# A change to a kernel

A Trainium2 kernel in raw Bass. Each change is traced through the code before it is run; then its result is given, and at the end why.

## The inputs

From the reference program:

~~~python
D_MODEL = 1024
BATCH = 1
SEQ = 512
DEPTH = 2
DEC_BATCH = 8
DEC_SEQ = 1
PAST_LEN = 1024
PAGE_SIZE = 128
N_A_LAYERS = DEPTH // 2
N_B_LAYERS = DEPTH - N_A_LAYERS
RET_HEADS = 4
RET_DK = D_MODEL // RET_HEADS
RET_DV = 2 * RET_DK
RET_CHUNK = 128
ROPE_BASE = 10000.0
DIFF_HEADS = 8
DIFF_DH = D_MODEL // (2 * DIFF_HEADS)
DIFF_W = DIFF_HEADS * 2 * DIFF_DH
Q_BLOCK = 128
REL_BUCKETS = 32
REL_MAX_DIST = 128
FFN_DIM = 2816
LN_EPS = 1e-5
DEEPNORM_ALPHA = (2.0 * DEPTH) ** 0.25
DEEPNORM_BETA = (8.0 * DEPTH) ** -0.25
kernel_name = "yoco_retention_diffattn_decoder_step"
_drawn_inputs = setup_inputs
def setup_inputs(seed: int = 0) -> dict:
    key = jax.random.key(seed)
    ks = jax.random.split(key, 20)
    f32 = jnp.float32
    n_pages = PAST_LEN // PAGE_SIZE
    n_used = DEC_BATCH * n_pages
    n_pool = n_used + n_used // 4
    def nrm(k, shape, scale):
        return jax.random.normal(k, shape, f32) * scale
    perm = jax.random.permutation(ks[5], n_pool)[:n_used]
    return {
        "x_prompt": nrm(ks[0], (BATCH, SEQ, D_MODEL), 1.0),
        "x_sample": nrm(ks[1], (DEC_BATCH, DEC_SEQ, D_MODEL), 1.0),
        "state_ret": nrm(ks[2], (N_A_LAYERS, DEC_BATCH, RET_HEADS, RET_DK, RET_DV), 0.5),
        "cache_k": nrm(ks[3], (n_pool, PAGE_SIZE, DIFF_HEADS, 2 * DIFF_DH), 1.0),
        "cache_v": nrm(ks[4], (n_pool, PAGE_SIZE, DIFF_HEADS, 2 * DIFF_DH), 1.0),
        "page_table": perm.reshape(DEC_BATCH, n_pages).astype(jnp.int32),
        "ln_g": 1.0 + nrm(ks[6], (DEPTH, 3, D_MODEL), 0.02),
        "ln_b": nrm(ks[7], (DEPTH, 3, D_MODEL), 0.02),
        "ffn_w_in": nrm(ks[8], (DEPTH, 2, D_MODEL, 2 * FFN_DIM), D_MODEL ** -0.5),
        "ffn_w_out": nrm(ks[9], (DEPTH, 2, FFN_DIM, D_MODEL), DEEPNORM_BETA * FFN_DIM ** -0.5),
        "ret_w_in": nrm(ks[10], (N_A_LAYERS, D_MODEL, 2 * RET_HEADS * RET_DK + 2 * RET_HEADS * RET_DV), D_MODEL ** -0.5),
        "ret_w_out": nrm(ks[11], (N_A_LAYERS, RET_HEADS * RET_DV, D_MODEL), DEEPNORM_BETA * (RET_HEADS * RET_DV) ** -0.5),
        "w_kv": nrm(ks[12], (D_MODEL, 2 * DIFF_W), D_MODEL ** -0.5),
        "diff_w_q": nrm(ks[13], (N_B_LAYERS, D_MODEL, DIFF_W), D_MODEL ** -0.5),
        "diff_w_o": nrm(ks[14], (N_B_LAYERS, DIFF_W, D_MODEL), DEEPNORM_BETA * DIFF_W ** -0.5),
        "diff_lambda": nrm(ks[15], (N_B_LAYERS, 4, DIFF_DH), 0.1),
        "diff_subln_g": 1.0 + nrm(ks[16], (N_B_LAYERS, 2 * DIFF_DH), 0.02),
        "rel_bias": nrm(ks[17], (REL_BUCKETS, DIFF_HEADS), 0.5),
    }
def setup_inputs(seed=0):
    import zlib
    import numpy as np
    out = dict(_drawn_inputs(seed))
    spreads = {}
    factors = {'diff_subln_g': 65.531}
    for name, (base, spread) in spreads.items():
        noise = np.random.default_rng([zlib.crc32(name.encode()), seed]).standard_normal(out[name].shape)
        drawn = base * np.exp(spread * noise) if base else spread * noise
        out[name] = __import__('jax').numpy.asarray(drawn.astype(out[name].dtype))
    for name, factor in factors.items():
        out[name] = (out[name] * factor).astype(out[name].dtype)
    return out
~~~

## The kernel

This version passes the check below. Parts that the changes do not touch are left out, as marked.

~~~python
import math
from contextlib import ExitStack
import numpy as np
import concourse.bass as bass
from concourse import mybir
F32 = mybir.dt.float32
F32R = mybir.dt.float32r
I32 = mybir.dt.int32
ACT = mybir.ActivationFunctionType
ALU = mybir.AluOpType
AX = mybir.AxisListType
P = 128
D = 1024
SEQ = 512
DEC = 8
T = SEQ + DEC
HALF = T // 2
KT = D // P
# ... lines 19 to 21 left out
PAST = 1024
PAGE = 128
NPG = PAST // PAGE
RH = 4
DK = D // RH
DV = 2 * DK
DH = 64
NH = 8
TB = SEQ // P
BUCKETS = 32
EPS = 1e-5
# ... lines 33 to 38 stand in the diff
LINE = 640
STAGES = [("in0", 22), ("out0", 12), ("ret_in", 24), ("ret_out", 8), ("in1", 22), ("out1", 12),
          ("in2", 22), ("out2", 12), ("q", 4), ("kv", 8), ("o", 4), ("in3", 22), ("out3", 12)]
UB, UNITS = {}, 0
for _name, _nu in STAGES:
    UB[_name] = UNITS
# ... lines 45 to 51 stand in the diff
        base = [(nc.sbuf_base + 31) // 32 * 32]
        def at(name, shape, dt, off):
            return nc.alloc_sbuf_tensor_at(name, shape, dt, offset=off)
        def size(shape):
            return int(np.prod(shape[1:])) * 4
        def new(name, shape, dt=F32):
            off = base[0]
            base[0] += (size(shape) + 31) // 32 * 32
            return at(name, shape, dt, off)
        def sem(name):
            return ctx.enter_context(nc.semaphore(name))
# ... lines 63 to 67 left out
        off_hh = base[0]
# ... lines 69 to 72 left out
        X = new("X", [P, KT, T])
        off_ft = base[0]
        SG = new("SG", [P, 2, T])
        HF = new("HF", [P, 2, T])
        IDN = new("IDN", [P, P])
        ONES = new("ONES", [P, P])
# ... lines 79 to 96 stand in the diff
        LPR = at("LPR", [P, 2, DH], F32, off_hh + 13376)
        VBC = at("VBC", [P, DEC, DV], F32, off_hh)
        VT = at("VT", [P, 4, T], F32, off_hh + 16384)
# ... lines 100 to 107 left out
        RK = at("RK", [P, 2, T], F32, off_x + 4160)
# ... lines 109 to 116 left out
        QT = at("QT", [P, NH, T], F32, off_hh)
        KTT = at("KTT", [P, NH, T], F32, off_hh + 16640)
        WT = at("WT", [P, 1280], F32, off_hh + 33280)
        STRIP = at("STRIP", [P, 2, SEQ], F32, off_hh + 41472)
        OF = at("OF", [P, NH, T], F32, off_hl)
        o = off_hl + 16640
        VTOK = at("VTOK", [P, TB, D], F32, o)
        SS = [at("SS0", [P, 2, SEQ], F32, o + 16384), at("SS1", [P, 2, SEQ], F32, off_sp + 4928)]
        QHD = [at("QHD0", [P, SEQ], F32, o + 22528), at("QHD1", [P, SEQ], F32, off_ft + 6208)]
        KHD = [at("KHD0", [P, SEQ], F32, o + 20480), at("KHD1", [P, SEQ], F32, off_hh + 38400)]
# ... lines 127 to 141 stand in the diff
        raw_loaded = [sem("raw_loaded0"), sem("raw_loaded1")]
        hi_ready = sem("hi_ready")
# ... lines 144 to 160 left out
        xl_ready = sem("xl_ready")
        x_loaded = sem("x_loaded")
        const_loaded = sem("const_loaded")
        ones_ready = sem("ones_ready")
# ... lines 165 to 172 stand in the diff
        rope_step = sem("rope_step")
# ... lines 174 to 207 left out
        og_lo = sem("og_lo")
# ... lines 209 to 216 stand in the diff
        dvt_ready = sem("dvt_ready")
        v8d_done = sem("v8d_done")
        v8d_ready = sem("v8d_ready")
        v_out = sem("v_out")
        head_copied = sem("head_copied")
# ... lines 222 to 230 left out
        wt_ready = sem("wt_ready")
        pv_done = sem("pv_done")
        of_ready = sem("of_ready")
# ... lines 234 to 255 stand in the diff
        on_ln = sem("on_ln")
# ... lines 257 to 271 left out
        def _(sp):
# ... lines 273 to 303 left out
            for r in range(2):
# ... lines 305 to 311 stand in the diff
                    sp.wait_ge(page_used[s], b * 2 + pg // 4)
                    page = sp.value_load(PTAB[0:1, bass.ds(b * NPG + pg, 1)], min_val=0,
# ... lines 314 to 316 left out
            with sp.Fori(0, DEC) as b:
                for pg in range(NPG):
                    s = pg % 4
                    sp.wait_ge(page_used[s], b * 2 + (16 + pg // 4))
# ... lines 321 to 328 left out
        def _(pool):
            pool.memset(ONES[:, :], 1.0).then_inc(ones_ready, 1)
# ... lines 331 to 337 stand in the diff
            pool.wait_ge(line_sb, 1)
            pool.dma_start(bias_rep.rearrange("h (p c) -> h p c", p=P),
                           LN8[:, :].unsqueeze(1).to_broadcast([NH, P, LINE])).then_inc(line_out, 16)
# ... lines 341 to 344 left out
            for h in range(RH):
                pool.wait_ge(sn_ready, h * 16)
                pool.wait_ge(x_ready, KT)
                pool.wait_ge(xl_ready, KT * 2)
                pool.dma_start(RT[:, :], ret_tab[bass.ds(h, 1)].rearrange("a p c -> (a p) c")
                               ).then_inc(rt_loaded, 16)
                for b in range(DEC):
# ... lines 352 to 371 left out
                    if b >= 1:
                        pool.wait_ge(sn_ready, h * 16 + 2 * b)
                        pool.dma_start(state_s[b - 1, bass.ds(h, 1)].rearrange("a p t e -> (a p) t e"),
                                       SB[:, 1 - s, :, :]).then_inc(s_out[1 - s], 16)
                pool.wait_ge(sn_ready, h * 16 + 16)
# ... lines 377 to 383 stand in the diff
                pool.dma_start(k_t[:, bass.ds(i * 2, 2), :], KTT[:, bass.ds(i * 2, 2), :]).then_inc(k_out, 16)
            pool.wait_ge(dvt_ready, 8 * TB // 2)
            for j in range(TB):
                pool.dma_start(v_p[j], VTOK[:, j, :]).then_inc(v_out, 16)
            pool.wait_ge(v8d_ready, 8)
# ... lines 389 to 395 stand in the diff
                pool.tensor_copy(QHD[r][:, :], QT[:, h, 0:SEQ]).then_inc(head_copied, 1)
                pool.tensor_copy(KHD[r][:, :], KTT[:, h, 0:SEQ]).then_inc(head_copied, 1)
                pool.tensor_copy(VHD[r][:, :, :], VTOK[:, :, h * P:(h + 1) * P]).then_inc(head_copied, 1)
# ... lines 399 to 404 stand in the diff
                pool.wait_ge(strip_loaded[r], 16 * (NH // 2))
# ... lines 406 to 408 left out
            pool.wait_ge(v_out, 16 * (TB + 1))
# ... lines 410 to 412 left out
        def _(pe):
# ... lines 414 to 463 left out
            def layer_norm(n):
                pe.wait_ge(acc_ready, KT * (n + 1))
# ... lines 466 to 469 left out
                for d in range(KT):
                    pe.wait_ge(sq_ready, KT * n + d + 1)
# ... lines 472 to 477 left out
            for h in range(2):
# ... lines 479 to 487 stand in the diff
            with pe.Fori(0, RH) as h:
# ... lines 489 to 566 left out
            for c in range(2):
                pe.wait_ge(k_ready[c], 4)
            with pe.Fori(0, 2) as i:
                for r in range(2):
                    unit(i * 2 + (UB["kv"] + 4 + r), r, UK, 0, XH, XL, True, True, (vs_ready, i * 2 + r))
                    for c in range(2):
                        pe.wait_ge(vs_ready[c], i * 2 + (r + 1))
                        pe.wait_ge(dvt_ready, i * 8 + 4 * r + 2 * c)
                        for jb in range(TB):
                            mm = pe.transpose(PS[:, 4 + jb // 2, (jb % 2) * P:(jb % 2 + 1) * P],
                                              VS[:, c, jb * P:(jb + 1) * P], IDN[:, :])
                            if jb % 2:
# ... lines 579 to 585 stand in the diff
                kw = (qb + 1) * P
                if qb == 0:
                    pe.wait_ge(head_copied, i * 6 + (12 * part + 3 * r + 3))
                pe.wait_ge(ss_ready, i * 16 + (32 * part + 2 * max(n - 1, 0)))
                for m in range(2):
                    mm = pe.matmul(PS[:, (4, 2)[n % 2] + m, 0:kw], QHD[r][m * DH:(m + 1) * DH, qb * P:(qb + 1) * P],
# ... lines 592 to 617 stand in the diff
                    scores(i, part, 0)
                    for n in range(2 * TB):
                        r, qb = n // TB, n % TB
                        if n + 1 < 2 * TB:
                            scores(i, part, n + 1)
                        pages(i, r, qb // 2, range(4 * (qb % 2), 4 * (qb % 2) + 4))
                        pe.wait_ge(ww_ready, i * 8 + (16 * part + n + 1))
                        pe.wait_ge(wt_ready, i * 8 + (16 * part + n))
                        for kb in range(qb + 1):
                            mm = pe.transpose(PS[:, 6, kb * P:(kb + 1) * P], SS[n % 2][:, 0, kb * P:(kb + 1) * P],
                                              IDN[:, :])
                        mm.then_inc(wtr_done, 1)
                        if qb == TB - 1:
                            pe.wait_ge(wt_ready, i * 8 + (16 * part + n + 1))
                            pe.wait_ge(of_ready, i * 2 + (4 * part + r))
                            for q in range(TB):
                                for kb in range(q + 1):
                                    mm = pe.matmul(PS[:, 7, q * P:(q + 1) * P], VHD[r][:, kb, :],
# ... lines 636 to 660 stand in the diff
                pe.wait_ge(on_sq, d + 1)
# ... lines 662 to 673 left out
        def _(act):
# ... lines 675 to 700 left out
            def layer_norm(n):
# ... lines 702 to 707 left out
                act.activation(halves(RS[:, :]), PS[:, 6:8, 0:HALF], ACT.Ln, bias=EPS_LN, scale=1.0 / D).then_inc(ln_step, 1)
                act.wait_ge(ln_step, n + 1)
                act.activation(RS[:, :], RS[:, :], ACT.Exp, scale=-0.5).then_inc(rs_ready, 1)
                for d in range(KT):
                    act.wait_ge(scaled, KT * n + d + 1)
                    act.activation(XH[:, d, :], X[:, d, :], ACT.Identity, bias=LNB[:, n, d:d + 1]).then_inc(xh_ready, 1)
                    act.wait_ge(xh_ready, KT * (n + 1) + d + 1)
                    act.activation(X[:, d, :], X[:, d, :], ACT.Identity, bias=LNB[:, n, d:d + 1]).then_inc(x_ready, 1)
            act.wait_ge(x_loaded, 16)
            for d in range(KT):
                act.activation(XH[:, d, :], X[:, d, :], ACT.Copy).then_inc(xh_ready, 1)
            ahead(0, 0, True)
            ahead(0, 1, True)
# ... lines 721 to 727 stand in the diff
            with act.Fori(0, RH) as h:
                for j in range(6):
                    for c in range(2):
                        act.wait_ge(half_done, h * 12 + (4 * ub + 2 * j + c + 1))
                        if j < 2:
                            act.wait_ge(rope_step, h * 12 + 6 * j)
                            act.wait_ge(rn_sqm, h * 4)
                            a = act.activation(halves(RX[:, c, :]), tile_ps(c), ACT.Copy,
                                               scale=1.0 if j == 0 else DK ** -0.5)
# ... lines 737 to 767 left out
                for b in range(DEC):
                    for t in range(2):
                        act.wait_ge(sn_ready, h * 16 + max(0, 2 * b + t - 1))
                        act.activation(TMP[:, t, :], VBC[:, b, :], ACT.Copy,
                                       scale=RK[:, t, SEQ + b:SEQ + b + 1]).then_inc(kv_ready, 1)
# ... lines 773 to 825 left out
            def exps(i, part, n):
# ... lines 827 to 829 left out
                for m in range(2):
                    act.activation(SS[n % 2][:, m, 0:kw], SS[n % 2][:, m, 0:kw], ACT.Exp, bias=ST[:, o + m:o + m + 1],
                                   accum_out=ST[:, o + 2 + m:o + 3 + m]).then_inc(ex_ready, 1)
            def heads(part):
                with act.Fori(0, NH // 4) as i:
                    exps(i, part, 0)
                    for n in range(2 * TB):
                        r, qb = n // TB, n % TB
                        if n + 1 < 2 * TB:
                            exps(i, part, n + 1)
                        act.wait_ge(wtr_done, i * 8 + (16 * part + n + 1))
                        if qb == 0:
                            act.wait_ge(pv_done, i * 2 + (4 * part + r))
                        act.activation(WT[:, turned_at(qb):turned_at(qb + 1)], PS[:, 6, 0:(qb + 1) * P], ACT.Copy
                                       ).then_inc(wt_ready, 1)
                        if qb == TB - 1:
                            act.wait_ge(pv_done, i * 2 + (4 * part + r + 1))
# ... lines 847 to 856 stand in the diff
                act.activation(halves(RSN[:, d, :]), PS[:, (6, 4)[d % 2]:(6, 4)[d % 2] + 2, 0:HALF], ACT.Ln, bias=EPS_1,
                               scale=1.0 / (2 * DH)).then_inc(on_ln, 1)
            for d in range(NH + 1):
                if d < NH:
                    act.wait_ge(on_ln, d + 1)
                    act.activation(RSN[:, d, :], RSN[:, d, :], ACT.Exp, scale=-0.5).then_inc(on_rs, 1)
                if d >= 1:
                    act.wait_ge(on_mul, d)
                    act.activation(HH[:, d - 1, :], OF[:, d - 1, :], ACT.Copy).then_inc(on_hi, 1)
# ... lines 866 to 873 left out
        def _(dve):
# ... lines 875 to 949 left out
            for d in range(KT):
                dve.wait_ge(xh_ready, d + 1)
                dve.tensor_tensor(XL[:, d, :], X[:, d, :], XH[:, d, :].bitcast(F32), ALU.subtract).then_inc(xl_ready, 1)
# ... lines 953 to 955 left out
            dve.tensor_tensor(LPR[:, :, :], LV[:, 0:4:2, :], LV[:, 1:4:2, :], ALU.mult).then_inc(lam_step, 1)
            dve.wait_ge(lam_step, 1)
            dve.tensor_reduce(DOT, LPR[:, :, :], AX.X, ALU.add).then_inc(lam_step, 1)
            dve.wait_ge(lam_exp, 1)
            dve.tensor_tensor(NLAM, EXPD[:, 1:2], EXPD[:, 0:1], ALU.subtract).then_inc(lam_step, 1)
            dve.wait_ge(lam_step, 3)
            dve.tensor_scalar(NLAM, NLAM, -LAMBDA_INIT, None, ALU.add).then_inc(lam_step, 1)
            dve.tensor_scalar(SUBG, SUBG, 1.0 - LAMBDA_INIT, None, ALU.mult).then_inc(lam_step, 1)
# ... lines 964 to 974 stand in the diff
            with dve.Fori(0, RH) as h:
# ... lines 976 to 1041 left out
            layer_norm(3)
            uq, uk = UB["q"] // 2, UB["kv"] // 2
# ... lines 1044 to 1055 stand in the diff
            with dve.Fori(0, 2) as i:
                for r in range(2):
                    for c in range(2):
                        n = 2 * r + c
                        dve.wait_ge(vs_ready[c], i * 2 + (r + 1))
                        dve.tensor_copy(VN[:, bass.ds(i * 4 + n, 1), :].rearrange("p a c -> p (a c)"),
                                        VS[:, c, SEQ:T]).then_inc(vn_ready, 1)
                        for g in range(2):
                            dve.wait_ge(dvt_done, i * 8 + (2 * n + g + 1))
                            dve.tensor_copy(VTOK[:, 2 * g:2 * g + 2, bass.ds(i * 512 + n * P, P)],
                                            PS[:, 4 + g, 0:2 * P].rearrange("p (j e) -> p j e", j=2)
                                            ).then_inc(dvt_ready, 1)
# ... lines 1068 to 1073 stand in the diff
                kw = (qb + 1) * P
                j0 = SEQ - kw
                ss = SS[n % 2]
                if qb == 0:
                    dve.wait_ge(strip_loaded[r], i * 16 + (32 * part + 16))
                dve.wait_ge(sc_done, i * 8 + (16 * part + n + 1))
                dve.wait_ge(wtr_done, i * 8 + (16 * part + max(n - 1, 0)))
                for m in range(2):
                    dve.scalar_tensor_tensor(ss[:, m, 0:kw], PS[:, (4, 2)[n % 2] + m, 0:kw], DH ** -0.5,
                                             STRIP[:, r, j0:j0 + kw], ALU.mult, ALU.add).then_inc(ss_ready, 1)
                dve.wait_ge(ss_ready, i * 16 + (32 * part + 2 * n + 2))
                dve.tensor_reduce(ST[:, 8 * (n % 2):8 * (n % 2) + 2], ss[:, :, 0:kw], AX.X, ALU.max, negate=True
                                  ).then_inc(mx_ready, 1)
            def weights(i, part, n):
# ... lines 1088 to 1090 left out
                dve.wait_ge(ex_ready, i * 16 + (32 * part + 2 * n + 2))
                dve.reciprocal(ST[:, o + 4:o + 6], ST[:, o + 2:o + 4]).then_inc(rc_ready, 1)
                dve.wait_ge(rc_ready, i * 16 + (32 * part + 2 * n + 1))
                dve.tensor_tensor(ST[:, o + 6:o + 7], ST[:, o + 5:o + 6], NLAM, ALU.mult).then_inc(rc_ready, 1)
                dve.tensor_scalar(ss[:, 0, 0:kw], ss[:, 0, 0:kw], ST[:, o + 4:o + 5], None, ALU.mult
                                  ).then_inc(s0n_ready, 1)
                dve.wait_ge(rc_ready, i * 16 + (32 * part + 2 * n + 2))
# ... lines 1098 to 1179 stand in the diff
                dve.tensor_tensor(SG[:, d % 2, :], OF[:, d, :], OF[:, d, :], ALU.mult).then_inc(on_sq, 1)
            for d in range(NH + 1):
# ... lines 1182 to 1200 left out
def shape_tables():
    f = np.float32
    identity = np.eye(P, dtype=f)
    half = DK // 2
    inv = f(10000.0) ** (-np.arange(half, dtype=f) / f(half))
    pos = np.concatenate([np.arange(SEQ), np.full(DEC, PAST)]).astype(f)
    ang = (inv[:, None] * pos[None, :]).astype(f).astype(np.float64)
    rope = np.stack([np.cos(ang), np.sin(ang)]).astype(f)
    gamma = 1.0 - 2.0 ** (-5.0 - np.arange(RH, dtype=np.float64))
    ret = np.zeros((RH, P, T), f)
    d = np.arange(SEQ)[None, :] - np.arange(P)[:, None]
    tok = np.arange(TB)[None, :] * P + np.arange(P)[:, None]
    for h in range(RH):
        ret[h, :, :SEQ] = np.where(d >= 0, gamma[h] ** np.maximum(d, 0), 0.0)
        ret[h, :, SEQ:SEQ + TB] = gamma[h] ** (SEQ - 1 - tok)
        ret[h, :, SEQ + TB] = gamma[h]
    def bucket(n):
        n = np.maximum(n, 0)
        exact = BUCKETS // 2
        nf = np.maximum(n, 1).astype(f)
        large = exact + (np.log(nf / f(exact)) / f(math.log(128 / exact)) * f(BUCKETS - exact)).astype(np.int32)
        return np.where(n < exact, n, np.minimum(large, BUCKETS - 1))
# ... lines 1223 to 1232 stand in the diff
    from concourse.bass_utils import run_bass_kernel_spmd
    def tiles(w):
        w = np.asarray(w)
# ... lines 1236 to 1238 left out
    w_in = np.stack([tiles(w).reshape(2, FFN // UC, P, KT, UC).swapaxes(0, 1) for w in ffn_in])
    w_out = np.stack([tiles(w) for w in np.asarray(ffn_w_out).reshape(4, FFN, D)])
    r = tiles(np.asarray(ret_w_in)[0])
# ... lines 1242 to 1248 stand in the diff
        "w_out": w_out.reshape(16, P, FT, UC),
        "w_ret_in": r.reshape(24, P, KT, UC),
        "w_ret_out": tiles(np.asarray(ret_w_out)[0]),
# ... lines 1252 to 1258 left out
        "cache_v": np.asarray(cache_v).reshape(n_pool, PAGE, D),
        "pages": np.asarray(page_table).reshape(1, DEC * NPG),
        "lam_vecs": np.broadcast_to(np.asarray(diff_lambda)[0], (P, 4, DH)),
# ... lines 1262 to 1268 stand in the diff
    args = {k: nc.dram_tensor(k, v.shape, mybir.dt.from_np(v.dtype), kind="ExternalInput").ap()
# ... lines 1270 to 1285 left out
~~~

## The check

Each version is built for the chip and then run in the instruction-level simulator with its race detector on. The run must end, and the outputs must be finite and agree with the reference within bounds. A version can fail by a data race, a semaphore race, a deadlock, NaN or inf, wrong values, a read of memory that it has not written, or a refusal by the build. The simulator fills memory that was never written with NaN and refuses most reads of bytes that still belong to an earlier tile.

## Change 1, to the kernel above

~~~diff
--- before.py
+++ after.py
@@ -33,6 +33,7 @@
 ALPHA = (2.0 * DEPTH) ** 0.25
 LAMBDA_INIT = 0.8 - 0.6 * math.exp(-0.3)
 MASKED = -1e30
+PAIRS = DEC * NH
 UC = 256
 UK = 8
 USZ = UK * UC
@@ -45,7 +46,7 @@
     UNITS += _nu
 def trunk_kernel(nc, x_t, w_in, w_out, w_ret_in, w_ret_out, w_q, w_kv, w_o, ln_g, ln_b, state,
                  cache_kt, cache_v, pages, lam_vecs, subln_g, rel_bias,
-                 identity, rope, ret_tab, onehot_line, line_mask, onehot_past,
+                 identity, rope, ret_tab, onehot_line, line_mask, onehot_past, rel_rows, row_tab,
                  y_t, state_p, state_s, k_t, v_p, v_s, bias_rep, v_rows):
     ctx = ExitStack()
     with ctx:
@@ -79,18 +80,17 @@
         LNG = new("LNG", [P, 6, KT])
         LNB = new("LNB", [P, 6, KT])
         COL = new("COL", [P, 16])
-        BD = new("BD", [P, NPG, NH, 2])
-        BN = new("BN", [P, NH, 2])
+        ROWS = new("ROWS", [P, 2 * PAIRS + 2 + NH])
         PTAB = new("PTAB", [1, DEC * NPG], I32)
         off_sp = base[0]
-        EPS_LN, EPS_1, SUBG, NLAM, LAMW = (COL[:, i:i + 1] for i in range(5))
+        EPS_LN, EPS_1, SUBG, NLAM, SIGN = (COL[:, i:i + 1] for i in range(5))
+        NMAX, NMAX1, SHIFT, SUM, OWN_EXP, TOTAL = (COL[:, i:i + 1] for i in range(10, 16))
         DOT, EXPD = COL[:, 6:8], COL[:, 8:10]
         SQ = SG
         RS = at("RS", [P, T], F32, off_ft + 2 * T * 4)
         ACC = at("ACC", [P, T], F32, off_ft + 3 * T * 4)
         OHL = at("OHL", [BUCKETS, LINE], F32, off_hh)
         LMASK = at("LMASK", [NH, LINE], F32, off_hh + 2560)
-        OHP = at("OHP", [BUCKETS, NPG + 1, P], F32, off_hh + 5120)
         RB = at("RB", [BUCKETS, NH], F32, off_hh + 9728)
         LN8 = at("LN8", [NH, LINE], F32, off_hh + 9792)
         LV = at("LV", [P, 4, DH], F32, off_hh + 12352)
@@ -127,15 +127,22 @@
         VHD = [at("VHD0", [P, TB, P], F32, o + 26624), at("VHD1", [P, TB, P], F32, o + 24576)]
         RSN = at("RSN", [P, NH, T], F32, off_hh + 16640)
         PG = at("PG", [P, 4, D], F32, off_x)
-        SCA = at("SCA", [P, DEC, NPG, 2 * NH], F32, off_sp)
-        QB = at("QB", [P, DEC, NH, 2], F32, off_sp + 4096)
+        SCA = at("SCA", [P, PAST], F32, off_sp)
+        OHP = at("OHP", [BUCKETS, PAST], F32, off_sp)
+        RBX = at("RBX", [BUCKETS, P], F32, off_sp + 4096)
         VN = at("VN", [P, NH, DEC], F32, off_sp + 4608)
         ST = at("ST", [P, 16], F32, off_sp + 4864)
         V8D = at("V8D", [DEC, D], F32, off_sp + 4928)
         VS = at("VS", [P, 2, T], F32, off_ft)
-        small = [at(f"DS{i}", [P, P], F32, off_ft + 512 * i) for i in range(8)]
-        M1, DG, PRD, SN, MB, SUMS, RC, WN = small
-        WD = at("WD", [P, DEC, NPG, NH], F32, off_ft + 4160)
+        QP = at("QP", [P, NH, P], F32, off_ft)
+        WP = at("WP", [P, 2, NPG, PAIRS], F32, off_ft)
+        WD = at("WD", [P, NPG, PAIRS], F32, off_ft + 4160)
+        o = off_sp + 4928 + 4096
+        PRD = at("PRD", [P, PAIRS, 2], F32, o)
+        OVR = at("OVR", [PAIRS, P], F32, o)
+        COMB = at("COMB", [P, PAIRS], F32, o + 512)
+        COMB_OWN = at("COMB_OWN", [P, PAIRS], F32, o + 768)
+        OWN = at("OWN", [P, NH, DEC], F32, o + 1024)
         end = max(off_sp + 8256 + DV * 4, off_sp + 4928 + D * 4)
         assert end <= nc.sbuf_usable_end, end - nc.sbuf_usable_end
         PS = ctx.enter_context(nc.psum_tensor("PS", [P, 8, 512], F32))
@@ -165,8 +172,6 @@
         line_mm = sem("line_mm")
         line_sb = sem("line_sb")
         line_out = sem("line_out")
-        bd_mm = sem("bd_mm")
-        bd_ready = sem("bd_ready")
         lam_step = sem("lam_step")
         lam_exp = sem("lam_exp")
         rope_in = [sem("rope_in0"), sem("rope_in1")]
@@ -209,8 +214,11 @@
         q_ready = [sem("q_ready0"), sem("q_ready1")]
         k_ready = [sem("k_ready0"), sem("k_ready1")]
         k_out = sem("k_out")
-        qb_zero = sem("qb_zero")
-        qb_ready = sem("qb_ready")
+        bias_loaded = sem("bias_loaded")
+        rbx_ready = sem("rbx_ready")
+        slot_step = sem("slot_step")
+        qp_ready = sem("qp_ready")
+        wp_ready = sem("wp_ready")
         vs_ready = [sem("vs_ready0"), sem("vs_ready1")]
         vn_ready = sem("vn_ready")
         dvt_done = sem("dvt_done")
@@ -234,22 +242,18 @@
         pt_loaded = sem("pt_loaded")
         page_loaded = [sem(f"page_loaded{i}") for i in range(4)]
         page_used = [sem(f"page_used{i}") for i in range(4)]
-        sca_ready = sem("sca_ready")
-        pagemax_ready = sem("pagemax_ready")
-        pagemax_turned = sem("pagemax_turned")
-        maxdiag_ready = sem("maxdiag_ready")
-        max_spread = sem("max_spread")
         newprod_ready = sem("newprod_ready")
         newscore_done = sem("newscore_done")
-        shifted = sem("shifted")
+        shift_ready = sem("shift_ready")
         dec_exp = sem("dec_exp")
-        pagesum_ready = sem("pagesum_ready")
-        sum_spread = sem("sum_spread")
+        comb_ready = sem("comb_ready")
+        wd_done = sem("wd_done")
         wd_ready = sem("wd_ready")
         soft_step = sem("soft_step")
+        ov_step = sem("ov_step")
+        ov_turned = sem("ov_turned")
         res_done = [sem("res_done0"), sem("res_done1")]
         acc_zero = sem("acc_zero")
-        dof_ready = sem("dof_ready")
         new_step = sem("new_step")
         on_sq = sem("on_sq")
         on_mm = sem("on_mm")
@@ -305,7 +309,7 @@
                 load(w_o[r], UB["o"] // 2, r, UK)
             sp.dma_start(PTAB[:, :], pages).then_inc(pt_loaded, 16)
             sp.wait_ge(pt_loaded, 16)
-            sp.wait_ge(v_out, 16 * (TB + 1))
+            sp.wait_ge(xl_ready, KT * 5)
             with sp.Fori(0, DEC) as b:
                 for pg in range(NPG):
                     s = pg % 4
@@ -331,7 +335,7 @@
             pool.memset(COL[:, 0:1], EPS / ALPHA ** 2).then_inc(ones_ready, 1)
             pool.memset(COL[:, 1:2], EPS).then_inc(ones_ready, 1)
             for dst, src in ((IDN[:, :], identity), (LNG[:, :, :], ln_g), (LNB[:, :, :], ln_b),
-                             (OHL[:, :], onehot_line), (LMASK[:, :], line_mask), (OHP[:, :, :], onehot_past),
+                             (OHL[:, :], onehot_line), (LMASK[:, :], line_mask), (ROWS[:, :], row_tab),
                              (RB[:, :], rel_bias), (COL[:, 2:3], subln_g), (LV[:, :, :], lam_vecs),
                              (COS[:, :], rope[0]), (SIN[:, :], rope[1])):
                 pool.dma_start(dst, src).then_inc(const_loaded, 16)
@@ -377,7 +381,8 @@
                 pool.dma_start(state_s[DEC - 1, bass.ds(h, 1)].rearrange("a p t e -> (a p) t e"),
                                SB[:, 1, :, :]).then_inc(s_out[1], 16)
             pool.wait_ge(half_done, 2 * UB["q"])
-            pool.memset(QB[:, :, :, :], 0.0).then_inc(qb_zero, 1)
+            pool.dma_start(OHP[:, :], onehot_past).then_inc(bias_loaded, 16)
+            pool.dma_start(RBX[:, :], rel_rows).then_inc(bias_loaded, 16)
             for i in range(4):
                 pool.wait_ge(k_ready[0], i + 1)
                 pool.wait_ge(k_ready[1], i + 1)
@@ -389,7 +394,7 @@
             pool.dma_start(v_s, V8D[:, :]).then_inc(v_out, 16)
             for r in range(2):
                 pool.dma_start(STRIP[:, r, :], strip(r)).then_inc(strip_loaded[r], 16)
-            for h in range(NH):
+            def copy_head(h):
                 r = h % 2
                 if h >= 2:
                     pool.wait_ge(pv_done, h - 1)
@@ -399,6 +404,38 @@
                 if 1 <= h < NH - 1:
                     pool.wait_ge(ss_ready, 8 * h)
                     pool.dma_start(STRIP[:, 1 - r, :], strip(h + 1)).then_inc(strip_loaded[1 - r], 16)
+            pool.wait_ge(v8d_done, NH)
+            pool.wait_ge(v8d_ready, NH)
+            pool.wait_ge(vn_ready, NH)
+            copy_head(0)
+            pool.memset(QP[:, :, :], 0.0).then_inc(slot_step, 1)
+            pool.wait_ge(slot_step, 1)
+            qp = QP[:, :, :].rearrange("p h c -> p (h c)")
+            for b in range(DEC):
+                if b >= 1:
+                    pool.wait_ge(page_used[3], 2 * b)
+                    pool.memset(QP[:, :, 2 * NH * (b - 1):2 * NH * b], 0.0).then_inc(qp_ready, 1)
+                for m in range(2):
+                    c = 2 * NH * b + m
+                    if b or m:
+                        pool.wait_ge(qp_ready, 3 * b + m)
+                    pool.tensor_copy(qp[m * DH:(m + 1) * DH, c:c + (NH - 1) * (P + 2) + 1:P + 2],
+                                     QT[m * DH:(m + 1) * DH, :, SEQ + b]).then_inc(qp_ready, 1)
+                pool.wait_ge(qp_ready, 3 * b + 2)
+                if b % 2 == 0:
+                    copy_head(b // 2 + 1)
+            pool.wait_ge(page_used[3], 2 * DEC)
+            pool.memset(WP[:, :, :, :], 0.0).then_inc(slot_step, 1)
+            pool.wait_ge(slot_step, 2)
+            pool.wait_ge(wd_ready, 1)
+            for b in range(DEC):
+                if b >= 2:
+                    pool.wait_ge(page_used[3], 2 * DEC + 2 * (b - 1))
+                    pool.memset(WP[:, b % 2, :, NH * (b - 2):NH * (b - 1)], 0.0).then_inc(wp_ready, 1)
+                pool.tensor_copy(WP[:, b % 2, :, NH * b:NH * (b + 1)], WD[:, :, NH * b:NH * (b + 1)]
+                                 ).then_inc(wp_ready, 1)
+                if b % 2 == 1 and b // 2 + 5 < NH:
+                    copy_head(b // 2 + 5)
             pool.wait_ge(x_ready, 6 * KT)
             pool.dma_start(y_t, X[:, :, :]).then_inc(y_out, 16)
             for r in range(2):
@@ -479,9 +516,6 @@
                 mm = pe.matmul(PS[0:NH, 4 + h, 0:LINE // 2], RB[:, :], OHL[:, h * (LINE // 2):(h + 1) * (LINE // 2)],
                                start=True, stop=True)
             mm.then_inc(line_mm, 1)
-            for g in range(NPG + 1):
-                mm = pe.matmul(PS[:, 6, g * NH:(g + 1) * NH], OHP[:, g, :], RB[:, :], start=True, stop=True)
-            mm.then_inc(bd_mm, 1)
             ffn(0, 0)
             layer_norm(0)
             pe.wait_ge(xl_ready, KT * 2)
@@ -579,7 +613,6 @@
                                 mm.then_inc(dvt_done, 1)
                         pe.wait_ge(v8d_ready, i * 4 + 2 * r + c)
                         pe.transpose(PS[0:DEC, 6, 0:P], VS[:, c, SEQ:T], IDN[:, :]).then_inc(v8d_done, 1)
-            pe.wait_ge(qb_ready, 2)
             pe.wait_ge(v8d_ready, 8)
             def scores(i, part, n):
                 r, qb = n // TB, n % TB
@@ -592,26 +625,23 @@
                                    KHD[r][m * DH:(m + 1) * DH, 0:kw], start=True, stop=True)
                 mm.then_inc(sc_done, 1)
             def k_pages(i, r, a, pages):
+                if 0 in pages:
+                    pe.wait_ge(qp_ready, i * 12 + 3 * (2 * r + a) + 2)
                 for pg in pages:
                     pe.wait_ge(page_loaded[pg % 4], i * 128 + (64 * r + 32 * a + 16 * (pg // 4) + 16))
-                    if pg == 0:
-                        pe.wait_ge(sca_ready, i * 4 + max(0, 2 * r + a - 1))
                     for hd in range(NH):
-                        mm = pe.matmul(PS[:, a, pg * 16 + 2 * hd:pg * 16 + 2 * hd + 2],
-                                       PG[:, pg % 4, hd * P:(hd + 1) * P],
-                                       QB[:, bass.ds(i * 4 + (2 * r + a), 1), hd, :].rearrange("p a m -> p (a m)"),
-                                       start=True, stop=True)
+                        mm = pe.matmul(PS[:, pg // 4, (pg % 4) * P:(pg % 4 + 1) * P], QP[:, hd, :],
+                                       PG[:, pg % 4, hd * P:(hd + 1) * P], start=False, stop=True,
+                                       skip_group_check=True)
                     mm.then_inc(page_used[pg % 4], 1)
             def v_pages(i, r, a, pages):
+                if 0 in pages:
+                    pe.wait_ge(wp_ready, i * 8 + max(1, 2 * (2 * r + a)))
                 for pg in pages:
                     pe.wait_ge(page_loaded[pg % 4], i * 128 + (64 * r + 32 * a + 16 * (pg // 4) + 16 + 16 * 16))
-                    if pg == 0:
-                        pe.wait_ge(dof_ready, i * 4 + max(0, 2 * r + a - 1))
-                    for hd in range(NH):
-                        mm = pe.matmul(PS[:, a, hd:hd + 1], PG[:, pg % 4, hd * P:(hd + 1) * P],
-                                       WD[:, bass.ds(i * 4 + (2 * r + a), 1), pg, hd:hd + 1].rearrange("p a m -> p (a m)"),
-                                       start=(pg == 0 and hd == 0), stop=(pg == NPG - 1),
-                                       skip_group_check=True)
+                    for g in range(2):
+                        mm = pe.matmul(PS[0:PAIRS, g, :], WP[:, a, pg, :], PG[:, pg % 4, g * 512:(g + 1) * 512],
+                                       start=False, stop=True, skip_group_check=True)
                     mm.then_inc(page_used[pg % 4], 1)
             def heads(part, pages):
                 with pe.Fori(0, NH // 4) as i:
@@ -636,25 +666,30 @@
                                                    WT[:, turned_at(q) + kb * P:turned_at(q) + (kb + 1) * P],
                                                    start=(kb == 0), stop=(kb == q))
                             mm.then_inc(pv_done, 1)
+            pe.wait_ge(bias_loaded, 32)
+            pe.wait_ge(rbx_ready, 1)
+            for g in range(2):
+                pe.matmul(PS[:, g, :], RBX[:, :], OHP[:, g * 512:(g + 1) * 512], start=True, stop=True,
+                          skip_group_check=True)
             heads(0, k_pages)
-            pe.wait_ge(pagemax_ready, 1)
+            pe.wait_ge(newprod_ready, 3)
             pe.wait_ge(ss_ready, 4 * NH)
-            pe.transpose(PS[:, 4, 0:P], M1[:, :], IDN[:, :]).then_inc(pagemax_turned, 1)
-            pe.wait_ge(maxdiag_ready, 1)
-            pe.matmul(PS[:, 5, 0:P], ONES[:, :], DG[:, :], start=True, stop=True).then_inc(max_spread, 1)
-            pe.wait_ge(newprod_ready, 1)
-            pe.wait_ge(wt_ready, 2 * NH)
-            for m in range(2):
-                mm = pe.matmul(PS[:, (6, 2)[m], 0:DEC * NH], ONES[m * DH:(m + 1) * DH, :],
-                               PRD[m * DH:(m + 1) * DH, 0:64], start=True, stop=True)
-            mm.then_inc(newscore_done, 1)
-            pe.wait_ge(pagesum_ready, 1)
-            pe.wait_ge(of_ready, NH // 2)
-            pe.matmul(PS[:, 7, 0:P], ONES[:, :], SUMS[:, :], start=True, stop=True).then_inc(sum_spread, 1)
-            pe.wait_ge(wd_ready, 1)
+            pe.matmul(PS[:, 2, 0:1], PRD[:, :, :].rearrange("p x m -> p (x m)"), ONES[:, 0:1], start=True, stop=False)
+            pe.matmul(PS[:, 2, 0:1], RBX[:, :], IDN[0:BUCKETS, 0:1], start=False, stop=True).then_inc(newscore_done, 1)
+            pe.wait_ge(comb_ready, 2)
+            for pg in range(NPG):
+                mm = pe.matmul(PS[:, 4, pg * PAIRS:(pg + 1) * PAIRS], SCA[:, pg * P:(pg + 1) * P], COMB[:, :],
+                               start=True, stop=True)
+            mm.then_inc(wd_done, 1)
+            pe.matmul(PS[:, 3, 0:PAIRS], ONES[:, :], COMB_OWN[:, :], start=True, stop=True).then_inc(wd_done, 1)
+            for g in range(2):
+                pe.matmul(PS[0:PAIRS, g, :], ROWS[:, PAIRS + 2:2 * PAIRS + 2], SCA[:, g * 512:(g + 1) * 512],
+                          start=True, stop=True, skip_group_check=True)
+            pe.wait_ge(wd_ready, 2)
             heads(1, v_pages)
-            pe.wait_ge(dof_ready, DEC)
             pe.wait_ge(of_ready, NH)
+            pe.wait_ge(ov_step, 2)
+            pe.transpose(PS[:, 6, 0:PAIRS], OVR[:, :], IDN[0:PAIRS, 0:PAIRS]).then_inc(ov_turned, 1)
             pe.wait_ge(ss_ready, 8 * NH)
             pe.wait_ge(wt_ready, 4 * NH)
             for d in range(NH):
@@ -721,7 +756,6 @@
             act.wait_ge(lam_step, 2)
             act.activation(EXPD, DOT, ACT.Exp).then_inc(lam_exp, 1)
             act.wait_ge(line_out, 16)
-            act.wait_ge(bd_ready, 4)
             ffn(0)
             layer_norm(0)
             ub = UB["ret_in"] // 2
@@ -847,10 +881,10 @@
                             act.activation(OF[:, bass.ds(i * 2 + (4 * part + r), 1), 0:SEQ]
                                            .rearrange("p a c -> p (a c)"), PS[:, 7, :], ACT.Copy).then_inc(of_ready, 1)
             heads(0)
-            act.wait_ge(shifted, 1)
-            act.activation(SCA[:, :, :, :], SCA[:, :, :, :], ACT.Exp).then_inc(dec_exp, 1)
-            act.wait_ge(shifted, 2)
-            act.activation(SN[:, :], SN[:, :], ACT.Exp).then_inc(dec_exp, 1)
+            act.wait_ge(shift_ready, 1)
+            act.activation(SCA[:, :], PS[:, 0:2, :].rearrange("p g c -> p (g c)"), ACT.Exp, bias=SHIFT, scale=DH ** -0.5,
+                           accum_out=SUM).then_inc(dec_exp, 1)
+            act.activation(OWN_EXP, PS[:, 2, 0:1], ACT.Exp, bias=SHIFT, scale=DH ** -0.5).then_inc(dec_exp, 1)
             heads(1)
             for d in range(NH):
                 act.wait_ge(on_mm, d + 1)
@@ -964,11 +998,9 @@
             dve.wait_ge(line_mm, 1)
             dve.tensor_tensor(LN8[:, :].rearrange("p (h c) -> p h c", h=2), PS[0:NH, 4:6, 0:LINE // 2],
                               LMASK[:, :].rearrange("p (h c) -> p h c", h=2), ALU.add).then_inc(line_sb, 1)
-            dve.wait_ge(bd_mm, 1)
-            for m in range(2):
-                dve.tensor_copy(BD[:, :, :, m], PS[:, 6, 0:NPG * NH].rearrange("p (g h) -> p g h", h=NH)
-                                ).then_inc(bd_ready, 1)
-                dve.tensor_copy(BN[:, :, m], PS[:, 6, NPG * NH:(NPG + 1) * NH]).then_inc(bd_ready, 1)
+            dve.wait_ge(lam_step, 4)
+            dve.scalar_tensor_tensor(SIGN, ROWS[:, PAIRS + 1:PAIRS + 2], NLAM, ROWS[:, PAIRS:PAIRS + 1],
+                                     ALU.mult, ALU.add).then_inc(lam_step, 1)
             ffn(0)
             layer_norm(0)
             ub = UB["ret_in"] // 2
@@ -1044,12 +1076,6 @@
             with dve.Fori(0, 2) as i:
                 for r in range(2):
                     ahead(i + (uq + 1), r)
-            dve.wait_ge(q_ready[0], NH // 2)
-            dve.wait_ge(q_ready[1], NH // 2)
-            dve.wait_ge(qb_zero, 1)
-            for m in range(2):
-                dve.tensor_copy(QB[m * DH:(m + 1) * DH, :, :, m],
-                                QT[m * DH:(m + 1) * DH, :, SEQ:T].rearrange("p h b -> p b h")).then_inc(qb_ready, 1)
             with dve.Fori(0, 2) as i:
                 for r in range(2):
                     ahead(i + (uk + 1), r)
@@ -1068,6 +1094,19 @@
                         dve.wait_ge(v8d_done, i * 4 + (n + 1))
                         dve.tensor_copy(V8D[:, bass.ds(i * 512 + n * P, P)], PS[0:DEC, 6, 0:P]).then_inc(v8d_ready, 1)
                     ahead(i + (uk + 3), r)
+            dve.wait_ge(bias_loaded, 32)
+            dve.tensor_scalar(RBX[:, :], RBX[:, :], DH ** 0.5, None, ALU.mult).then_inc(rbx_ready, 1)
+            dve.memset(PRD[:, :, :], 0.0).then_inc(newprod_ready, 1)
+            dve.wait_ge(newprod_ready, 1)
+            dve.wait_ge(q_ready[0], NH // 2)
+            dve.wait_ge(q_ready[1], NH // 2)
+            dve.wait_ge(k_ready[0], NH // 2)
+            dve.wait_ge(k_ready[1], NH // 2)
+            for m in range(2):
+                rows = slice(m * DH, (m + 1) * DH)
+                dve.tensor_tensor(PRD[rows, :, m].rearrange("p (b h) -> p b h", b=DEC),
+                                  QT[rows, :, SEQ:T].rearrange("p h b -> p b h"),
+                                  KTT[rows, :, SEQ:T].rearrange("p h b -> p b h"), ALU.mult).then_inc(newprod_ready, 1)
             dve.wait_ge(v_out, 16 * (TB + 1))
             def biased(i, part, n):
                 r, qb = n // TB, n % TB
@@ -1098,82 +1137,54 @@
                 dve.wait_ge(s0n_ready, i * 8 + (16 * part + n + 1))
                 dve.scalar_tensor_tensor(ss[:, 0, 0:kw], ss[:, 1, 0:kw], ST[:, o + 6:o + 7], ss[:, 0, 0:kw],
                                          ALU.mult, ALU.add).then_inc(ww_ready, 1)
-            def k_scores(i, r, a):
-                dve.wait_ge(page_used[3], i * 8 + (4 * r + 2 * a + 2))
-                dve.scalar_tensor_tensor(
-                    SCA[:, bass.ds(i * 4 + (2 * r + a), 1), :, :].rearrange("p a g m -> p (a g m)"), PS[:, a, 0:P],
-                    DH ** -0.5, BD[:, :, :, :].rearrange("p g h m -> p (g h m)"), ALU.mult, ALU.add
-                ).then_inc(sca_ready, 1)
-            def v_sums(i, r, a):
-                dve.wait_ge(page_used[3], i * 8 + (4 * r + 2 * a + 2 + 2 * DEC))
-                dve.tensor_copy(OF[:, :, bass.ds(i * 4 + (SEQ + 2 * r + a), 1)].rearrange("p h a -> p (h a)"),
-                                PS[:, a, 0:NH]).then_inc(dof_ready, 1)
-            def heads(part, sequence_done):
+            def heads(part):
                 with dve.Fori(0, NH // 4) as i:
                     biased(i, part, 0)
                     for n in range(2 * TB):
                         if n + 1 < 2 * TB:
                             biased(i, part, n + 1)
                         weights(i, part, n)
-                        if n % 2:
-                            sequence_done(i, n // TB, (n % TB) // 2)
-            heads(0, k_scores)
-            MC = COL[:, 10:11]
+            heads(0)
             def step(n):
                 dve.wait_ge(soft_step, n)
-            dve.wait_ge(sca_ready, DEC)
-            dve.tensor_reduce(M1[:, :].rearrange("p (b m) -> p b m", b=DEC), SCA[:, :, :, :].rearrange("p b g m -> p b m g"),
-                              AX.X, ALU.max).then_inc(pagemax_ready, 1)
-            dve.tensor_tensor(PRD[:, 0:DEC * NH].rearrange("p (b h) -> p b h", b=DEC),
-                              QT[:, :, SEQ:T].rearrange("p h b -> p b h"), KTT[:, :, SEQ:T].rearrange("p h b -> p b h"),
-                              ALU.mult).then_inc(newprod_ready, 1)
-            dve.wait_ge(pagemax_turned, 1)
-            dve.tensor_reduce(MC, PS[:, 4, 0:P], AX.X, ALU.max).then_inc(soft_step, 1)
+            dve.wait_ge(page_used[3], 2 * DEC)
+            dve.tensor_reduce(NMAX, PS[:, 0:2, :].rearrange("p g c -> p (g c)"), AX.X, ALU.max, negate=True
+                              ).then_inc(soft_step, 1)
             step(1)
-            dve.tensor_scalar(DG[:, :], IDN[:, :], MC, None, ALU.mult).then_inc(maxdiag_ready, 1)
             dve.wait_ge(newscore_done, 1)
-            sn = SN[:, :].rearrange("p (b h m) -> p b h m", b=DEC, m=2)
-            for m in range(2):
-                dve.scalar_tensor_tensor(sn[:, :, :, m], PS[:, (6, 2)[m], 0:DEC * NH].rearrange("p (b h) -> p b h", b=DEC),
-                                         DH ** -0.5, BN[:, :, m].unsqueeze(1).to_broadcast([P, DEC, NH]),
-                                         ALU.mult, ALU.add).then_inc(soft_step, 1)
+            dve.tensor_scalar(NMAX1, PS[:, 2, 0:1], -1.0, NMAX, ALU.mult, ALU.min).then_inc(soft_step, 1)
+            step(2)
+            dve.tensor_scalar(SHIFT, NMAX1, DH ** -0.5, None, ALU.mult).then_inc(shift_ready, 1)
+            dve.wait_ge(dec_exp, 2)
+            dve.tensor_tensor(TOTAL, SUM, OWN_EXP, ALU.add).then_inc(soft_step, 1)
             step(3)
-            dve.wait_ge(max_spread, 1)
-            dve.tensor_tensor(MB[:, :], PS[:, 5, 0:P], SN[:, :], ALU.max).then_inc(soft_step, 1)
+            dve.reciprocal(TOTAL, TOTAL).then_inc(soft_step, 1)
             step(4)
-            def over_pages(t):
-                return t[:, :].rearrange("p (b m) -> p b m", b=DEC).unsqueeze(2).to_broadcast([P, DEC, NPG, 2 * NH])
-            dve.tensor_tensor(SCA[:, :, :, :], SCA[:, :, :, :], over_pages(MB), ALU.subtract).then_inc(shifted, 1)
-            dve.tensor_tensor(SN[:, :], SN[:, :], MB[:, :], ALU.subtract).then_inc(shifted, 1)
-            dve.wait_ge(dec_exp, 2)
-            dve.tensor_reduce(SUMS[:, :].rearrange("p (b m) -> p b m", b=DEC),
-                              SCA[:, :, :, :].rearrange("p b g m -> p b m g"), AX.X, ALU.add).then_inc(pagesum_ready, 1)
-            dve.wait_ge(sum_spread, 1)
-            dve.tensor_tensor(RC[:, :], PS[:, 7, 0:P], SN[:, :], ALU.add).then_inc(soft_step, 1)
+            dve.tensor_tensor(TOTAL, TOTAL, SIGN, ALU.mult).then_inc(soft_step, 1)
             step(5)
-            dve.reciprocal(RC[:, :], RC[:, :]).then_inc(soft_step, 1)
-            step(6)
-            rc1 = RC[:, :].rearrange("p (x m) -> p x m", m=2)[:, :, 1]
-            dve.tensor_scalar(rc1, rc1, NLAM, None, ALU.mult).then_inc(soft_step, 1)
-            step(7)
-            dve.tensor_tensor(SCA[:, :, :, :], SCA[:, :, :, :], over_pages(RC), ALU.mult).then_inc(soft_step, 1)
-            dve.tensor_tensor(SN[:, :], SN[:, :], RC[:, :], ALU.mult).then_inc(soft_step, 1)
-            step(9)
-            sca = SCA[:, :, :, :].rearrange("p b g (h m) -> p (b g h) m", m=2)
-            dve.tensor_tensor(WD[:, :, :, :].rearrange("p b g h -> p (b g h)"), sca[:, :, 0], sca[:, :, 1], ALU.add
+            dve.tensor_scalar(COMB[:, :], ROWS[:, 0:PAIRS], TOTAL, None, ALU.mult).then_inc(comb_ready, 1)
+            dve.wait_ge(comb_ready, 1)
+            dve.tensor_scalar(COMB_OWN[:, :], COMB[:, :], OWN_EXP, None, ALU.mult).then_inc(comb_ready, 1)
+            dve.wait_ge(wd_done, 1)
+            dve.tensor_copy(WD[:, :, :].rearrange("p g x -> p (g x)"), PS[:, 4, :]).then_inc(wd_ready, 1)
+            dve.wait_ge(wd_done, 2)
+            dve.wait_ge(vn_ready, NH)
+            dve.tensor_tensor(OWN[:, :, :], PS[:, 3, 0:PAIRS].rearrange("p (b h) -> p h b", b=DEC), VN[:, :, :], ALU.mult
                               ).then_inc(wd_ready, 1)
-            snx = SN[:, :].rearrange("p (x m) -> p x m", m=2)
-            dve.tensor_tensor(WN[:, 0:DEC * NH], snx[:, :, 0], snx[:, :, 1], ALU.add).then_inc(soft_step, 1)
-            heads(1, v_sums)
-            step(10)
-            own = M1[:, 0:DEC * NH].rearrange("p (h b) -> p h b", b=DEC)
-            dve.tensor_tensor(own, WN[:, 0:DEC * NH].rearrange("p (b h) -> p h b", b=DEC), VN[:, :, :], ALU.mult
-                              ).then_inc(new_step, 1)
+            heads(1)
+            dve.wait_ge(page_used[3], 4 * DEC)
+            dve.tensor_tensor(SCA[0:PAIRS, :].rearrange("p (h c) -> p h c", h=NH),
+                              PS[0:PAIRS, 0:2, :].rearrange("p g (h c) -> p (g h) c", c=P),
+                              ROWS[0:PAIRS, 2 * PAIRS + 2:2 * PAIRS + 2 + NH].unsqueeze(2).to_broadcast([PAIRS, NH, P]),
+                              ALU.mult).then_inc(ov_step, 1)
+            dve.wait_ge(ov_step, 1)
+            dve.tensor_reduce(OVR[:, :], SCA[0:PAIRS, :].rearrange("p (h c) -> p c h", h=NH), AX.X, ALU.add
+                              ).then_inc(ov_step, 1)
+            dve.wait_ge(ov_turned, 1)
+            dve.tensor_tensor(OF[:, :, SEQ:T], PS[:, 6, 0:PAIRS].rearrange("p (b h) -> p h b", b=DEC), OWN[:, :, :],
+                              ALU.add).then_inc(new_step, 1)
+            dve.wait_ge(of_ready, NH)
             dve.wait_ge(new_step, 1)
-            dve.wait_ge(dof_ready, DEC)
-            dve.tensor_tensor(OF[:, :, SEQ:T], OF[:, :, SEQ:T], own, ALU.add).then_inc(new_step, 1)
-            dve.wait_ge(of_ready, NH)
-            dve.wait_ge(new_step, 2)
             for d in range(NH):
                 if d >= 2:
                     dve.wait_ge(on_mm, d - 1)
@@ -1223,10 +1234,11 @@
     n = SEQ - 1 - np.arange(LINE)
     line = (bucket(n)[None, :] == np.arange(BUCKETS)[:, None]).astype(f)
     mask = np.repeat(np.where(n < 0, MASKED, 0.0).astype(f)[None, :], NH, 0)
-    n = PAST - np.arange(PAST).reshape(NPG, P)
-    n = np.concatenate([n, np.zeros((1, P), n.dtype)])
-    past = (bucket(n)[None] == np.arange(BUCKETS)[:, None, None]).astype(f)
-    return identity, rope, ret, line, mask, past
+    past = (bucket(PAST - np.arange(PAST))[None] == np.arange(BUCKETS)[:, None]).astype(f)
+    row = np.arange(P)
+    rows = np.concatenate([row[:, None] // 2 == np.arange(PAIRS), row[:, None] % 2 == np.arange(2),
+                           np.zeros((P, PAIRS)), row[:, None] % NH == np.arange(NH)], 1).astype(f)
+    return identity, rope, ret, line, mask, past, rows
 def kernel(x_prompt, x_sample, state_ret, cache_k, cache_v, page_table, ln_g, ln_b, ffn_w_in, ffn_w_out,
            ret_w_in, ret_w_out, w_kv, diff_w_q, diff_w_o, diff_lambda, diff_subln_g, rel_bias):
     from concourse import bacc
@@ -1242,7 +1254,7 @@
     r = np.stack([np.stack([r[h], r[4 + h], r[8 + 2 * h], r[9 + 2 * h], r[16 + 2 * h], r[17 + 2 * h]])
                   for h in range(RH)])
     n_pool = np.asarray(cache_k).shape[0]
-    identity, rope, ret, line, mask, past = shape_tables()
+    identity, rope, ret, line, mask, past, rows = shape_tables()
     arrays = {
         "x_t": x.T.reshape(KT, P, T).swapaxes(0, 1),
         "w_in": w_in.reshape(88, P, KT, UC),
@@ -1262,7 +1274,8 @@
         "subln_g": np.asarray(diff_subln_g).reshape(P, 1),
         "rel_bias": np.asarray(rel_bias),
         "identity": identity, "rope": rope, "ret_tab": ret, "onehot_line": line, "line_mask": mask,
-        "onehot_past": past,
+        "onehot_past": past, "row_tab": rows,
+        "rel_rows": np.broadcast_to(np.asarray(rel_bias)[:, None, :, None], (BUCKETS, DEC, NH, 2)).reshape(BUCKETS, P),
     }
     arrays = {k: np.ascontiguousarray(v) for k, v in arrays.items()}
     nc = bacc.Bacc("TRN2", target_bir_lowering=False, num_devices=1)
~~~

### Trace

1. Hunks in order.
- Signature: `rel_rows` and `row_tab` are added.
- SBUF: `BD`/`BN` go and `ROWS` [128,138] comes. `SCA` becomes [128,1024] with `OHP` on its bytes, and `RBX` is new. `QP`/`WP` lie on `VS`, and `WD` shrinks. `PRD`, `OVR`, `COMB`, `COMB_OWN`, `OWN` start at off_sp+9024.
- Semaphores are swapped. SP now waits on `xl_ready` instead of `v_out`.
- Pool fills `QP`/`WP` between head copies.
- PE accumulates scores in banks 0-1 over all sequences, does a short softmax in banks 2-4, then sums V in banks 0-1.
- ACT drops `bd_ready` and has two new exps. DVE has a new softmax and a new final sum.
- Host tables change to match.

2. Bytes. `ROWS` is 138*4=552, rounded to 576. The removed `BD` (512) plus `BN` (64) was also 576, so off_sp does not move. From off_sp: `SCA` 0-4096, `RBX` to 4608, `VN` to 4864, `ST` to 4928, `V8D`/`SS1` to 9024, `PRD` to 9536, `COMB` to 9792, `COMB_OWN` to 10048, `OWN` to 10304. `end` is off_sp+8256+2048=10304, which fits exactly. From off_ft: `QP`/`WP` 0-4096, `WD` 4160-6208, `QHD1` from 6208. No overlap arises among values live together.

3. Does dropping `bd_ready` uncover the constants at off_hh? `OHP` no longer sits there. `RB`/`OHL` are read before `line_mm`, `LMASK` by the add that gives `line_sb`, and `LPR` earlier on DVE. `act.wait_ge(line_out, 16)` follows them all. The `const_loaded` list keeps its length.

4. `SIGN` waits `lam_step` 4. Increments are product 1, reduce 2, subtract 3, add 4 (final `NLAM`), SUBG 5, all on DVE's FIFO. ROWS columns 64 and 65 are even and odd, so the result is 1 or NLAM per row, as intended.

5. SP now loads pages after `xl_ready, KT * 5`. Can a page overwrite live X? The count is KT for the input plus KT for each of norms 0-3; `XL` is the last value derived from X there. Pages 0-3 then wait `page_used` 0. The definition of `off_x` and the later residual code are left out; the printed lines show no later reader of the old X before pages end.

6. The `OHP`/`RBX` DMA waits `half_done, 2*UB["q"]`, the point at which `QB` was cleared before. Earlier tenants of off_sp are not printed. DVE waits `bias_loaded` 32 before scaling `RBX`; PE waits 32 and `rbx_ready`.

7. `QP` over `VS`: Pool waits `v8d_done` 8, `v8d_ready` 8, `vn_ready` 8, and earlier `dvt_ready`. All VS readers have ended. The flat index 16b+m+130h gives head h, column 16b+2h+m. For b=0 `qp_ready` reaches 2; b=1 clears at 3 and copies at 4, 5; b=7 ends at 23. PE wants 3b+2, that is 2, 5, ..., 23. The clear of sequence b-1 waits `page_used[3]` 2b, its page 7. Both Pool copies keep each core on its own partitions.

8. Could Pool and PE lock? Pool does b=0, then `copy_head(1)`, which waits `ss_ready` 8 for the next strip. PE reaches `scores(3)` at n=2 before `k_pages` of b=1; DVE's `biased(3)` needs `wtr_done` 2, given at n=1. So 8 arrives while PE stands at b=1, and Pool goes on to `qp_ready` 5. Head 1 is copied before `scores(4)`. After b=2, `copy_head(2)` needs `pv_done` 1 and then `ss_ready` 16, given by `scores(7)` ahead of b=3. After b=4 and b=6 the same holds with 24 and 32. No cycle in part 0.

9. Part 1: `copy_head(4)` was done in part 0, so heads 4 can start. `WP` is cleared after `page_used[3]` 16, and `wd_ready` 1 releases the copies. `wp_ready` is 1, 2, then 4, 6, ..., 14; PE wants 1, 2, 4, 6, then 9, 10, 12, 14. Slot b%2 equals `a`. Pool's b=2 waits 18, b=5 waits 24, b=7 waits 28: each is sequence b-2 finished. Head 5 follows b=1 and needs `ss_ready` 40, given before b=1's pages; head 6 follows b=3 with 48; head 7 follows b=5, wanted by `scores(4)` after b=4 is done. It moves.

10. PSUM. The bias matmul opens banks 0 and 1 with `start=True` over all 512 columns and 128 rows; later matmuls with `start=False` add. The Trainium skill's PSUM page says a matmul without the first flag adds where the bit is set, and the bit is set throughout. Other sequences' rows get zero products, so each row keeps its own scores. Kv results in these banks were evacuated: `v8d_ready` 8 rests on `vs_ready`, and heads on K copies.

11. Softmax. DVE reads banks 0-1 after `page_used[3]` 16. PE's bank 2 write waits `ss_ready` 32, so all part-0 score reads are over. `PRD` columns are (b,h,m) with the other half zeroed; the RBX product with identity column 0 adds bucket 0 times 8, right for distance 0. `SHIFT` is minus the maximum over 8. ACT starts at `shift_ready`, after DVE's reads. `SCA` overwrites `OHP` only after newscore, behind the bias matmuls in PE order. `soft_step` 1-5 matches its waits.

12. Does PE reuse a bank too soon? Bank 4 and bank 3 products wait `comb_ready` 2, after `dec_exp` 2, so ACT has left banks 0-2. Zero ROWS columns times finite SCA write 0 into rows 0-63 of banks 0-1. `wd_ready` 2 covers DVE's reads of 4 and 3 before part-1 scores. The K=32 and K=128 matmuls into one bank both use row group 0, in program order; the PSUM page's collision case is different row tiles of one tiling mode, which this is not.

13. V values. WD[key,x] sums the two signed rows; PS[x, h*128+c] holds all heads, and the x%8==h mask selects one. `OVR` replaces `PRD` after its PE reads. The transposition to bank 6 waits `of_ready` 8; ACT copies WT before OF, so bank 6 is idle. DVE reads it, then issues `on_sq`, before PE rewrites bank 6.

14. Operands: no DVE op takes two PSUM inputs, Pool touches only SBUF, and DVE's two SBUF inputs start in equal quadrants (rows 0 or 64 in `PRD`). Each (b,h,m) order agrees with `rel_rows`.

15. Weighing: no fault followed from printed lines. The riskiest access is the page load moved ahead over `off_x`, closed by `sp.wait_ge(xl_ready, KT * 5)`; next is QP over VS, closed by the three Pool waits. The unseen tenants of off_sp and off_x leave some risk. The forecast is a pass.

Verdict before the run: it passes the check (chance of passing: 80 in 100).

### Result

The version passed the check.

## Why change 1 passed

A near version failed with a data race:

~~~text
RaceCondition: Serialization hazard (Pool instruction with Q7 core 0 reading SBUF partitions 64-79 then Pool instruction with Q7 core 4 reading SBUF partitions 64-79): the earlier instruction is Pool instruction #118 and engine Pool is only synchronized with Pool instructions through #116 when the current instruction issues; two Q7 cores both reading, or both writing, the same 16 SBUF partitions at the same time can corrupt data and hang the Pool engine (seen on trn2 hardware). Make the Pool engine wait for the earlier instruction's completion before it issues the current one.
Earlier instruction:
[cut]
~~~

From that version to this one:

~~~diff
--- before.py
+++ after.py
@@ -418,6 +418,9 @@
                 for m in range(2):
                     c = 2 * NH * b + m
+                    if b or m:
+                        pool.wait_ge(qp_ready, 3 * b + m)
                     pool.tensor_copy(qp[m * DH:(m + 1) * DH, c:c + (NH - 1) * (P + 2) + 1:P + 2],
                                      QT[m * DH:(m + 1) * DH, :, SEQ + b]).then_inc(qp_ready, 1)
+                pool.wait_ge(qp_ready, 3 * b + 2)
                 if b % 2 == 0:
                     copy_head(b // 2 + 1)
~~~

The rule comes from the message. Two Q7 cores must not both read, or both write, the same 16 SBUF partitions unless Pool is synchronized with the earlier instruction when the current one issues. The Trainium skill's GPSIMD page adds that consecutive Pool instructions are no barrier between cores.

Cores are counted from an operand's start partition. The `m = 1` copy takes `m * DH:(m + 1) * DH`, which starts at 64, so its core 0 reads partitions 64-79. The whole-height copies in `copy_head` start at 0, so their core 4 reads 64-79.

At b=0 `copy_head(1)` follows at once, and its `h >= 2` wait does not apply. The message names core 0, then core 4, on 64-79, with Pool synchronized only through #116. Likely the pair is the `m = 1` copy (#118) and the `QHD` copy, both reading `QT`; the message does not name the lines.

The line `pool.wait_ge(qp_ready, 3 * b + 2)` closes this: at b=0 it waits for 2, both copies done. The added `3 * b + m` wait orders the clear, whose core 4 writes 64-79, before the copy whose core 0 writes there. For b >= 1 it also puts the previous `copy_head` reads behind a completed Pool instruction. Removing only that wait was not run.

On a chip. No chip run of this version is shown, and a pass in the simulator leaves that open.

The trace in hindsight. The forecast was right, but the trace never met the hazard that decides this neighbourhood. Step 7 is false: "Both Pool copies keep each core on its own partitions." The `m = 1` copy starts at 64, so core 0 works on 64-79, core 1 on 80-95, up to core 3 on 112-127; core 4 takes 64-79 in any whole-height copy that starts at 0. Step 7 counted `qp_ready` correctly (2, then 3, 4, 5, ending at 23) but never used it as the order between cores. Step 1 is wrong that `WD` shrinks: both shapes hold 512 values, 2048 bytes per partition, which changes nothing in the outcome. Steps 5 and 6 leaned on left-out lines about the earlier tenants of `off_x` and `off_sp`; the pass settles both for the simulator.

To carry over. When a change adds Pool compute on operands that start above partition 0, count the Q7 cores from that start and check for a completion wait between them and neighbouring Pool instructions that touch the same 16 partitions from another start.
